# A change to a kernel

A Trainium2 kernel in raw Bass. Each change is traced through the code before it is run; then its result is given, and at the end why.

## The inputs

From the reference program:

~~~python
D_MODEL = 1024
BATCH = 1
SEQ = 256
DEPTH = 2
N_MIXERS = 2
CONV_CHANNELS = D_MODEL
CONV_WIDTH = 31
HEAD_DIM = 64
HEADS_PER_GROUP = 4
DILATION_PAIRS = ((128, 1), (512, 4), (2048, 16))
N_GROUPS = len(DILATION_PAIRS)
N_HEADS = N_GROUPS * HEADS_PER_GROUP
D_ATTN = N_HEADS * HEAD_DIM
N_BUCKETS = 32
REL_MAX_DISTANCE = 2048
D_FF = -(-8 * D_MODEL // (3 * 256)) * 256
EPS = 1e-6
N_CONV_LAYERS = (DEPTH + 1) // 2
N_ATTN_LAYERS = DEPTH // 2
NEG_INF = -1e30
N_EVEN = (DEPTH + 1) // 2
N_ODD = DEPTH // 2
A_HEADS = D_MODEL // (4 * HEAD_DIM)
B_HEADS = D_MODEL // (2 * HEAD_DIM)
IDX_HEADS = 8
IDX_DIM = 64
TOPK_MAX = 256
C_HEADS = D_MODEL // HEAD_DIM
C_KV_HEADS = C_HEADS // 4
WINDOW = 128
FFN_HIDDEN = ((8 * D_MODEL // 3 + 255) // 256) * 256
Q_BLOCK = 128
NORM_EPS = 1e-6
EVEN_COLS = sum(EVEN_SIZES)
ODD_SIZES = (C_HEADS * HEAD_DIM, C_KV_HEADS * HEAD_DIM, C_KV_HEADS * HEAD_DIM)
ODD_COLS = sum(ODD_SIZES)
_drawn_inputs = setup_inputs
def setup_inputs(seed=0):
    out = dict(first_inputs(seed))
    for name, value in second_inputs(seed + 1).items():
        if name != "x":
            out[name + "_2"] = value
    return out
def setup_inputs(seed=0):
    import zlib
    import numpy as np
    out = dict(_drawn_inputs(seed))
    spreads = {}
    factors = {'conv_b_pw1': 4.965,
     'conv_b_dw': 2.94,
     'conv_ln_b': 5.83,
     'conv_b_pw2': 3.888,
     'norm_mix_2': 3.503,
     'norm_ffn_2': 7.197,
     'qn_a_2': 8.0,
     'kn_a_2': 8.0,
     'lam_q1_2': 4.285,
     'lam_k1_2': 3.817,
     'lam_q2_2': 8.0,
     'lam_k2_2': 8.0,
     'subln_a_2': 8.0,
     'qn_b_2': 8.0,
     'kn_b_2': 8.0,
     'qn_c_2': 106.715,
     'kn_c_2': 150.932,
     'sinks_c_2': 200.0}
    for name, (base, spread) in spreads.items():
        noise = np.random.default_rng([zlib.crc32(name.encode()), seed]).standard_normal(out[name].shape)
        drawn = base * np.exp(spread * noise) if base else spread * noise
        out[name] = __import__('jax').numpy.asarray(drawn.astype(out[name].dtype))
    for name, factor in factors.items():
        out[name] = (out[name] * factor).astype(out[name].dtype)
    return out
~~~

## The kernel

This version passes the check below. Parts that the changes do not touch are left out, as marked.

~~~python
from contextlib import ExitStack
import numpy as np
import concourse.bass as bass
from concourse import mybir
F32 = mybir.dt.float32
F32R = mybir.dt.float32r
ALU = mybir.AluOpType
ACT = mybir.ActivationFunctionType
AX = mybir.AxisListType
P = 128
T = 256
D = 1024
KD = 8
KF = 22
EPS = 1e-6
UW = T + 28
TW = T + 64
# ... lines 18 to 22 left out
RING = 6
LOOK = RING - 1
# ... lines 25 to 43 left out
DILATED = (0, 6, 2, 8, 4, 10, 1, 7, 3, 9, 5, 11, 12, 14, 16, 13, 15, 17)
# ... lines 45 to 56 left out
PRODUCTS = [
# ... lines 58 to 67 left out
PROD = {p.name: p for p in PRODUCTS}
def number_products():
    block = slot = mm = 0
    bank_slot, unit_mm = {}, {}
    for p in PRODUCTS:
        p.first_slot, p.block, p.slot, p.bank, p.before, p.tile_mm, p.tile_unit = slot, {}, {}, {}, {}, {}, {}
        for nt in range(p.tiles):
            n = 2 if nt in p.double else 0 if nt - 1 in p.double else 1
            p.slot[nt] = tuple(range(slot, slot + n))
            for s in p.slot[nt]:
                p.bank[s] = p.banks[(s - p.first_slot) % len(p.banks)]
                p.before[s] = bank_slot.get(p.bank[s])
                bank_slot[p.bank[s]] = s
            slot += n
        p.slots = slot - p.first_slot
        p.first_block = block
        for nt, kt in p.seq:
            p.block[nt, kt] = block
            block += 1
        total = sum(q.tiles * q.kts for q in PRODUCTS)
        for nt, kt in p.seq:
# ... lines 89 to 91 left out
            last = b % BLK == BLK - 1 or b == total - 1
            for s in p.slot[nt]:
                if last or kt == p.order[-1]:
                    mm += 1
                if kt == p.order[-1]:
                    p.tile_mm[s] = mm
            if last:
                unit_mm[b // BLK] = mm
            if kt == p.order[-1]:
                p.tile_unit[nt] = b // BLK
    return block, slot, unit_mm
N_BLOCKS, N_SLOTS, UNIT_MM = number_products()
N_UNITS = -(-N_BLOCKS // BLK)
def first_unit(name):
    return PROD[name].first_block // BLK
def split_to(name, nt):
    return min(PROD[name].tile_unit[nt] + LOOK, N_UNITS - 1)
# ... lines 109 to 113 left out
ADA_UNTIL = (("gu0", 17), ("dn0", 27), ("mixd", 35), ("gu1", 52), ("dn1", 62), ("mixe", 68), ("gu2", 87), ("dn2", N_ADA))
ADA_ENDS = {"gu0": "dn0", "dn0": "mixd", "mixd": "gu1", "gu1": "dn1", "dn1": "mixe", "mixe": "gu2", "gu2": "dn2", "dn2": "mixo"}
def number_ada():
    steps, n = {}, 0
    for name, until in ADA_UNTIL:
        a, b = first_unit(name) + LOOK, first_unit(ADA_ENDS[name]) + LOOK
# ... lines 120 to 127 left out
FFN_SLOTS = [(f"{a}{f}", nt) for f in range(4) for a, n in (("gu", 44), ("dn", 8)) for nt in range(n)]
def number_sums():
    at, b = {}, 0
    for name, nt in FFN_SLOTS:
        upto = low_to(name, nt - 1 if name == "dn2" and nt else nt)
        done = sum(k for v, k in ADA_AFTER.items() if v <= upto)
# ... lines 134 to 146 left out
AFTER_E = {
    3: [("const", 0)], 13: [("gain", 0), ("index", 0)], 14: [("index", 1)], 15: [("index", 2)],
# ... lines 149 to 166 left out
    22: [("fact", 4), ("exp", 5), ("score", 5)], 23: [("fact", 5)], 24: [("turn", 8), ("score", 6)],
    25: [("turn", 9), ("exp", 6)], 26: [("turn", 10), ("fact", 6), ("score", 7)],
    27: [("weigh", 4), ("turn", 11), ("exp", 7)], 28: [("weigh", 5), ("turn", 12), ("fact", 7)],
    29: [("turn", 13)], 30: [("weigh", 6), ("turn", 14), ("turn", 15)], 31: [("weigh", 7)]}
NORM_SET = (1, 1, 0, 0, 1, 1, 0, 0)
# ... lines 172 to 179 stand in the diff
def rows64(h):
    return slice(64 * (h % 2), 64 * (h % 2) + 64)
def kind_e(c):
    return "value" if c == 22 or 8 <= c < 12 else "query" if c < 4 or 12 <= c < 16 else "key" if c < 17 else "plain"
def kind_o(c):
    return "value" if c >= 10 else "query" if c < 8 else "key"
class Tiles:
    def __init__(self, cols_, kind, before=None):
        self.kind = [kind(c) for c in cols_]
        n = dict(before.total) if before else {"query": 0, "key": 0, "value": 0, "plain": 0, "norm": 0, "bank": 0}
        self.no, self.norm, self.bank = [], [], []
# ... lines 191 to 197 left out
        self.total = n
# ... lines 199 to 225 left out
    def wait_ge(self, sem, value):
        if self.had.get(sem.num, 0) < value:
            self.had[sem.num] = value
            self.e.wait_ge(sem, value)
    def then_inc(self, ins, sem, by=1):
        self.n[sem.num] = self.n.get(sem.num, 0) + by
        self.own = (sem, self.n[sem.num])
        ins.then_inc(sem, by)
    def settle(self):
        self.wait_ge(*self.own)
class Signals:
    def __init__(self, new):
        self.vec, self.vecb, self.k128 = new("vec"), new("vecb"), new("k128")
        self.xs = [new(f"xs{i}") for i in range(len(X_PARTS))]
        self.row, self.kdist, self.wq, self.koh = new("row"), new("kdist"), new("wq"), new("koh")
        self.rel, self.kmask, self.bd, self.out = new("rel"), new("kmask"), new("bd"), new("out")
        self.raw = [new(f"raw{i}") for i in range(RAW)]
        self.ara = [new(f"ara{i}") for i in range(ARAW)]
        self.uw = [new(f"uw{i}") for i in range(3)]
        self.ur = [new(f"ur{i}") for i in range(3)]
        self.tb = [new(f"tb{i}") for i in range(2)]
        self.be = [new(f"be{i}") for i in range(2)]
        self.bo = [new(f"bo{i}") for i in range(3)]
        self.hi, self.lo, self.mm, self.ev = new("hi"), new("lo"), new("mm"), new("ev")
        self.hi0, self.lo0 = new("hi0"), new("lo0")
        self.hh, self.hl = new("hh"), new("hl")
        self.sq, self.sqa, self.tot = new("sq"), new("sqa"), new("tot")
        self.sq2, self.sqa2, self.tot2 = new("sq2"), new("sqa2"), new("tot2")
        self.sd, self.rst, self.twa, self.twb, self.xf = new("sd"), new("rst"), new("twa"), new("twb"), new("xf")
# ... lines 255 to 260 stand in the diff
        self.lnt, self.lnx, self.lnq, self.lnf, self.lns, self.lnh, self.lnl = (
            new("lnt"), new("lnx"), new("lnq"), new("lnf"), new("lns"), new("lnh"), new("lnl"))
        self.colt, self.colc, self.dsc, self.dmax, self.dex = new("colt"), new("colc"), new("dsc"), new("dmax"), new("dex")
        self.dlog, self.de1, self.dsh, self.dtr, self.dpt = new("dlog"), new("de1"), new("dsh"), new("dtr"), new("dpt")
        self.dwe, self.dhh, self.dhl = new("dwe"), new("dhh"), new("dhl")
        self.qsq, self.bon, self.b5, self.qex = new("qsq"), new("bon"), new("b5"), new("qex")
        self.kr, self.qf, self.kc, self.pl, self.vb = new("kr"), new("qf"), new("kc"), new("pl"), new("vb")
        self.gqk, self.lam, self.lamx, self.iw, self.esc = new("gqk"), new("lam"), new("lamx"), new("iw"), new("esc")
        self.relu, self.sco, self.top, self.sel = new("relu"), new("sco"), new("top"), new("sel")
        self.em, self.ex, self.efa, self.esp = new("em"), new("ex"), new("efa"), new("esp")
        self.etr, self.b6, self.ewe, self.b7 = new("etr"), new("b6"), new("ewe"), new("b7")
        self.dsq, self.dno, self.dln, self.yhh, self.yhl = new("dsq"), new("dno"), new("dln"), new("yhh"), new("yhl")
        self.sk, self.osc, self.om, self.oex, self.ofa = new("sk"), new("osc"), new("om"), new("oex"), new("ofa")
        self.osp, self.otr, self.opt, self.owe, self.ohh, self.ohl = (
            new("osp"), new("otr"), new("opt"), new("owe"), new("ohh"), new("ohl"))
def program(nc, wall, ada, x_in, vec_in, wq_in, row_in, rel_in, k128, kdist, koh, kmask, kbias, scratch, uscr, out):
    with ExitStack() as ctx:
        S = Signals(lambda name: ctx.enter_context(nc.semaphore("s_" + name)))
# ... lines 279 to 283 left out
        X = sb("X", [P, KD, T])
# ... lines 285 to 288 left out
        HH = [sb(f"HH{i}", [P, KD, TW], F32R) for i in range(2)]
        HL = [sb(f"HL{i}", [P, KD, TW], F32R) for i in range(2)]
# ... lines 291 to 294 left out
        MOD, GM, FG, cond = sb("MOD", [P, 96]), sb("GM", [P, 4, 8]), sb("FG", [P, 8]), sb("cond", [P, 8])
        eps2, bcols = sb("eps2", [P, 2]), sb("bcols", [P, 8])
        epsb, epse = eps2[:, 0:1], eps2[:, 1:2]
        bcol = [bcols[:, i:i + 1] for i in range(8)]
        gqk, sc, rcol, lamt = sb("gqk", [P, 3]), sb("sc", [P, 8]), sb("rcol", [P, 2]), sb("lamt", [P, 2, 64])
        TMP = [sb(f"tmp{i}", [P, T]) for i in range(9)]
# ... lines 301 to 307 stand in the diff
            CV = sb("CV", [P, KD, T], F32, st)
            DG = [sb(f"DG{i}", [P, 32, 32], F32, st) for i in range(3)]
            UR = [sb(f"UR{i}", [P, 4, UW], F32, st) for i in range(3)]
            SQ8 = sb("SQ8", [P, KD, T], F32, st)
            id32, wq = sb("id32", [P, 32], F32, st), sb("wq", [P, KD, 32], F32, st)
            ohs, rels = sb("ohs", [32, NB], F32, st), sb("rels", [32, 12], F32, st)
# ... lines 314 to 337 left out
        with ExitStack() as st:
            sb("padg", [P, 16], F32, st)
            GH, GL = sb("GH", [P, KF, T], F32R, st), sb("GL", [P, KF, T], F32R, st)
# ... lines 341 to 350 left out
        def gain(i, nt):
            return (V("nm0", nt), V("nf0", nt), V("nm1", nt), V("nf1", nt), FG[:, nt:nt + 1], GM[:, 1, nt:nt + 1],
                    GM[:, 2, nt:nt + 1], GM[:, 3, nt:nt + 1])[i]
        def mod(l, i, nt):
            c = 48 * l + 8 * i + nt
            return MOD[:, c:c + 1]
        def slot_of(name, nt):
            return PROD[name].slot[nt][-1]
        def end_mm(name):
            return PROD[name].tile_mm[slot_of(name, PROD[name].tiles - 1 - (PROD[name].tiles - 2 in PROD[name].double))]
# ... lines 361 to 364 left out
        def norm_user(tiles, n):
            t = tiles if tiles is TE or n >= TE.total["norm"] else TE
            m = next(m for m, k in enumerate(t.kind) if k in ("query", "key") and t.norm[m] == n)
            return (S.qf, t.no[m] + 1) if t.kind[m] == "query" else (S.kr, t.no[m] + 1)
        def tile_end(tiles, m):
            n, k = tiles.no[m] + 1, tiles.kind[m]
# ... lines 371 to 378 stand in the diff
                    if before and nt == 0:
                        before(kt)
                    two = nt in p.double
                    u, c = divmod(p.block[nt, kt], BLK)
# ... lines 383 to 388 stand in the diff
                        pe.wait_ge(S.lo0, 1)
                    else:
                        pe.wait_ge(S.hi, u + 1)
                        pe.wait_ge(S.lo, u + 1)
                    for tt, s in enumerate(p.slot[nt]):
                        if kt == p.order[0] and p.before[s] is not None:
                            pe.wait_ge(S.ev, p.before[s] + 1)
                        ps = bank[p.bank[s]]
                        if two:
                            o, cols = ps[:, 0:2 * P], slice(tt * P, (tt + 1) * P)
                            mm = [(hh[:, kt, cols], wh), (hh[:, kt, cols], wl), (hl[:, kt, cols], wh)]
                        else:
                            o = ps[:, 0:width]
                            mm = [(wh, hh[:, kt, 0:width]), (wh, hl[:, kt, 0:width]), (wl, hh[:, kt, 0:width])]
                        for i, (l, r) in enumerate(mm):
                            ins = pe.e.matmul(o, l, r, start=(kt == p.order[0] and i == 0),
                                              stop=(kt == p.order[-1] and i == 2))
                        if last or kt == p.order[-1]:
                            pe.then_inc(ins, S.mm)
                    if kt == p.order[-1] and after:
                        after(nt)
                    if kt == p.order[3] and middle and (nt == 0 or nt >= p.lead):
                        middle(nt)
            def total(i):
                pe.wait_ge(S.k128, 48)
                pe.wait_ge(S.sqa, 6 * (i + 1))
                pe.e.matmul(bank[7][:, 0:T], ones[:, :], SQA[:, :], start=True, stop=False)
                pe.wait_ge(S.sq, 8 * (i + 1))
                pe.then_inc(pe.e.matmul(bank[7][:, 0:T], ones[:, :], SQB[:, :], start=False, stop=True), S.tot)
            def norm_ready(i):
                def ready(kt):
                    pe.wait_ge(S.hl, 8 * i + kt + 1)
                    if i >= 4:
                        pe.wait_ge(S.sh, 2 * (i - 3))
                return ready
# ... lines 424 to 438 left out
            def convolution():
# ... lines 440 to 452 left out
                def after(nt):
# ... lines 454 to 465 left out
                product("pw1", HH[NORM_SET[0]], HL[NORM_SET[0]], T, norm_ready(0), after,
                        lambda kt: total(0) if kt == KD - 1 else None)
# ... lines 468 to 472 left out
                pe.wait_ge(S.ev, PROD["pw1"].first_slot + PROD["pw1"].slots)
# ... lines 474 to 480 left out
                        pe.then_inc(shift, S.lnt)
                    pe.wait_ge(S.lnq, j + 1)
                    square = over_channels(bank[0], SQ8[:, j, :], j)
                pe.then_inc(square, S.lnt)
                product("pw2", HH[LN_SET], HL[LN_SET], T, lambda kt: pe.wait_ge(S.lnl, kt + 1))
# ... lines 486 to 495 stand in the diff
                pe.e.matmul(bk[:, 0:128], q[:, 0:128], k[:, 0:128], start=True, stop=True)
                return pe.e.matmul(bk[:, 128:384], q[:, 128:256], k[:, 0:256], start=True, stop=True)
            def turn(bk, s):
                for i in range(3):
                    ins = pe.e.transpose(bk[:, i * P:(i + 1) * P], s[:, i * P:(i + 1) * P], ident[:, :])
# ... lines 501 to 504 left out
            def dilated():
                def step(what, hs):
                    heads = (hs, hs + 4, hs + 8)
                    if what == "score":
                        for g, h in enumerate(heads):
                            n = 3 * hs + g
                            pe.wait_ge(S.ev, max(slot_of("mixd", DILATED.index(h // 2)), slot_of("mixd", DILATED.index(6 + h // 2))) + 1)
# ... lines 512 to 521 left out
                    if what == "weigh":
                        pe.wait_ge(S.dmax, 28)
                        pe.wait_ge(S.ev, PROD["mixd"].first_slot + PROD["mixd"].slots - (2 if hs < 2 else 0))
# ... lines 525 to 531 left out
                def after(nt):
                    if nt == 0:
                        total(2)
                    if nt == 11:
                        pe.wait_ge(S.rst, NORM_RST[2] + 1)
                        pe.wait_ge(S.dpt, 2)
                        for tt in range(2):
                            ins = pe.e.transpose(bank[7][:, tt * P:(tt + 1) * P], RST[NORM_RST[2] % 2][:, tt * P:(tt + 1) * P], ident[:, :])
# ... lines 540 to 544 left out
                def before(kt):
                    for w, hs in BEFORE_D.get(kt, ()):
                        step(w, hs)
                product("mixd", HH[NORM_SET[2]], HL[NORM_SET[2]], T, norm_ready(2), after)
                product("outd", HH[YD_SET], HL[YD_SET], T,
                        lambda kt: pe.wait_ge(S.dhl, 3 * (2 * (kt % 2) + 1) + kt // 2 + 1), None, before)
            def project(tiles, s):
# ... lines 552 to 557 left out
                if tiles.kind[m] == "value":
                    pe.wait_ge(S.vb, tiles.no[m] + 1)
                    for tt in range(2):
                        ins = pe.e.transpose(bank[5][:, tt * P:(tt + 1) * P], TM[m % 6][:, tt * P:(tt + 1) * P], ident[:, :])
                else:
                    pe.wait_ge(S.qsq, tiles.norm[m] + 1)
                    ins = pe.e.matmul(bank[5][:, 0:T], bones[:, :], TQ[tiles.norm[m] % 3][:, :], start=True, stop=True)
                pe.then_inc(ins, S.bon)
            def slotted(slot):
                def after(nt):
                    if nt == 1:
                        slot(2)
                    slot(2 * nt + 1)
                return dict(middle=lambda nt: slot(2 * nt), after=after)
# ... lines 572 to 575 left out
            def even():
                def score_bank(call):
                    n = SCORES_E.index(call)
                    if n < 2:
                        pe.wait_ge(S.ev, PROD["mixe"].first_slot)
# ... lines 581 to 627 left out
                def slot(s):
# ... lines 629 to 636 left out
                    if s == 16:
                        pe.wait_ge(S.twb, 1)
                        pe.wait_ge(S.sd, NORM_RST[4] + 2)
                    for w, k in AFTER_E.get(s, ()):
                        step(w, k)
                def ready(kt):
# ... lines 643 to 648 left out
            def odd():
                def step(what, hp):
                    if what == "score":
                        query_done(TO, hp)
                        key_done(TO, 8 + hp // 4)
                        for g in range(2):
                            n = 2 * hp + g
                            if n < 2:
                                pe.wait_ge(S.ev, PROD["mixo"].first_slot)
# ... lines 658 to 674 left out
                def slot(s):
# ... lines 676 to 678 left out
                    if s == 8:
                        pe.wait_ge(S.sd, NORM_RST[6] + 1)
# ... lines 681 to 683 left out
                product("outo", HH[YO_SET], HL[YO_SET], T, lambda kt: pe.wait_ge(S.ohl, kt + 1), None, lambda kt: slot(24 + kt))
# ... lines 685 to 692 left out
        def scalar_program():
            ac = Queue(nc.scalar)
            made = [0]
            def act(o, i, func, sem, **kw):
                ac.then_inc(ac.e.activation(o, i, func, **kw), sem)
            def load(o, i, sem):
                ac.then_inc(ac.e.dma_start(o, i), sem, 16)
            def highs(upto):
                for v in range(made[0], upto + 1):
                    ac.wait_ge(S.raw[v % RAW], 16 * (v // RAW + 1))
                    if v >= RING:
                        ac.wait_ge(S.mm, UNIT_MM[v - RING])
                    if v == 0:
                        f = FIRST_BLOCKS * P
                        act(whi[0][:, 0:f], raw[0][:, 0:f], ACT.Copy, S.hi0)
                        act(whi[0][:, f:], raw[0][:, f:], ACT.Copy, S.hi)
                        continue
                    act(whi[v % RING][:, :], raw[v % RAW][:, :], ACT.Copy, S.hi)
                made[0] = max(made[0], upto + 1)
            def streamed(i, nt):
                if i:
                    ac.wait_ge(S.ev, slot_of(NORM_OF[i], nt) + 1)
                else:
                    ac.wait_ge(S.xs[min(nt // 2, len(X_PARTS) - 1)], 16)
            def norm_high(i, nt):
                streamed(i, nt)
                if i:
                    ac.wait_ge(S.mm, end_mm(HH_BEFORE[i]))
# ... lines 721 to 743 left out
            def norm_root(i):
                ac.wait_ge(S.tot, i + 1)
                ac.wait_ge(S.eps, 2)
                k = NORM_RST[i]
                last = {2: "pw1", 4: "gu0", 5: "mixd", 7: "mixe", 9: "gu2"}.get(k)
                if last:
                    root(k, bank[7][:, 0:T], epsb, S.ev, PROD[last].first_slot + PROD[last].slots)
                elif k:
                    root(k, bank[7][:, 0:T], epsb, *((S.lnf, KD) if k == 3 else (S.xf, KD)))
                else:
                    root(k, bank[7][:, 0:T], epsb, None, 0)
# ... lines 755 to 765 left out
            def residual(name, i, before=None):
                p = PROD[name]
                for kt in p.order if before else ():
                    before(kt)
                    highs(min(p.block[0, kt] // BLK + LOOK, N_UNITS - 1))
                for nt in range(p.tiles):
                    highs(split_to(name, nt))
# ... lines 773 to 781 left out
            def inverse_root(o, src, scale):
                ac.wait_ge(S.eps, 2)
                act(o[:, :], src, ACT.Ln, S.sd, bias=epsb[:, 0:1], scale=scale)
                ac.settle()
                act(o[:, :], o[:, :], ACT.Exp, S.rst, scale=-0.5)
            def convolution():
# ... lines 788 to 800 left out
                def taps(j):
                    ac.wait_ge(S.cvt, j + 1)
                    ac.wait_ge(S.vecb, 16)
                    act(CV[:, j, :], bank[5 + j % 2][:, 0:T], ACT.Identity, S.cva, bias=V("bdw", j))
                for kt in range(KD):
                    norm_high(0, kt)
                    if kt % 2:
                        highs(kt // 2)
                    for m in {3: (0, 1, 2), 5: (3, 4), 7: (5, 6, 7)}.get(kt, ()):
                        square(0, m)
                for nt in range(16):
                    highs(at_first(split_to("pw1", nt), nt))
# ... lines 813 to 819 left out
                    if nt % 2 == 0:
                        ac.wait_ge(S.ev, slot_of("pw1", nt) + 1)
                        act(TMP[nt % 8][:, :], TMP[nt % 8][:, :], ACT.Sigmoid, S.sig, bias=V("bp1", 8 + nt // 2))
# ... lines 823 to 840 left out
                for kt in range(KD):
                    ac.wait_ge(S.lnf, kt + 1)
                    act(SQ8[:, kt, :], CV[:, kt, :], ACT.Silu, S.lns, bias=V("lnb", kt))
                    ac.settle()
                    act(HH[LN_SET][:, kt, 0:T], SQ8[:, kt, :], ACT.Copy, S.lnh)
# ... lines 846 to 867 stand in the diff
            def dilated():
                def step(what, hs):
                    heads = (hs, hs + 4, hs + 8)
                    ST = aST[hs % 2]
                    if what == "exp":
                        ac.wait_ge(S.dmax, 7 * hs + 7)
                        for g in range(3):
                            for i, (a, b) in enumerate(QB):
                                act(aS[hs % 2][:, g, a:b], aS[hs % 2][:, g, a:b], ACT.Exp, S.dex, scale=1.0,
                                    bias=ST[:, 1, 2 * g + i:2 * g + i + 1], accum_out=ST[:, 2, 2 * g + i:2 * g + i + 1])
# ... lines 878 to 888 left out
                    if what == "weigh":
                        ac.wait_ge(S.mm, end_mm("gu0"))
                        for g, h in enumerate(heads):
                            ac.wait_ge(S.dwe, 3 * hs + max(g, 1) + 1)
                            act(HH[YD_SET][rows64(h), h // 2, 0:T], bank[4 + g // 2][rows64(h), g % 2 * T:g % 2 * T + T],
                                ACT.Copy, S.dhh)
                for nt in range(18):
                    if nt - 1 in PROD["mixd"].double:
                        continue
                    highs(split_to("mixd", nt))
                    if nt == 0:
                        norm_root(2)
# ... lines 901 to 903 left out
                def before(kt):
                    for w, hs in BEFORE_D.get(kt, ()):
                        step(w, hs)
                residual("outd", 3, before)
            def project(tiles, name, s, gain, outs):
                k = tiles.kind
                m = (s - 6) // 2
                if s % 2 == 0 and 0 <= m < len(k) and k[m] == "key":
                    ac.wait_ge(S.kr, tiles.no[m] + 1)
                    for rs, o in outs(m):
                        ins = ac.e.activation(o, TM[m % 6][rs, :], ACT.Copy, scale=gain(m)[rs, :])
                    ac.then_inc(ins, S.kc)
                m = (s - 4) // 2
                if s % 2 == 0 and 0 <= m < len(k) and k[m] != "plain":
# ... lines 918 to 920 left out
                    else:
                        q = TQ[tiles.norm[m] % 3]
                        act(q[:, :], bank[5][:, 0:T], ACT.Ln, S.b5, bias=epsb[:, 0:1], scale=1.0 / 64)
# ... lines 924 to 926 left out
                if s % 2 and 0 <= m < len(k):
                    t, b = TM[m % 6], bcol[m % 6]
                    ac.wait_ge(S.ev, slot_of(name, m) + 1)
                    if k[m] == "plain":
                        act(outs(m), t[:, :], ACT.Identity, S.pl, bias=b[:, 0:1])
                    elif k[m] == "value":
                        act(t[:, :], t[:, :], ACT.Identity, S.vb, bias=b[:, 0:1])
                    else:
# ... lines 935 to 937 left out
                        act(TQ[n % 3][:, :], t[:, :], ACT.Square, S.qsq, bias=b[:, 0:1])
            def even():
# ... lines 940 to 950 left out
                def step(what, k):
# ... lines 952 to 960 left out
                    if what in ("dexp", "sexp"):
                        j = item(what, k)
                        ac.wait_ge(S.em, 5 * j + 5)
                        for g in range(2):
                            for i, (a, b) in enumerate(QB):
                                act(eS[j % 3][:, g, a:b], eS[j % 3][:, g, a:b], ACT.Exp, S.ex, scale=0.125,
                                    bias=eST[j % 3][:, 1, 2 * g + i:2 * g + i + 1],
# ... lines 968 to 990 left out
                def slot(s):
# ... lines 992 to 1006 left out
            def odd():
# ... lines 1008 to 1016 left out
                def step(what, hp):
                    if what == "exp":
                        ac.wait_ge(S.om, 7 * hp + 7)
                        ST = oST[hp % 3]
                        for g in range(2):
                            for i, (a, b) in enumerate(QB):
                                act(oS[hp % 3][:, g, a:b], oS[hp % 3][:, g, a:b], ACT.Exp, S.oex, scale=0.125,
                                    bias=ST[:, 1, 2 * g + i:2 * g + i + 1], accum_out=ST[:, 2, 2 * g + i:2 * g + i + 1])
# ... lines 1025 to 1030 left out
                    if what == "weigh":
                        ac.wait_ge(S.mm, end_mm("gu2"))
                        ac.wait_ge(S.owe, hp + 1)
                        act(HH[YO_SET][:, hp, 0:T], bank[7][:, 0:T], ACT.Copy, S.ohh)
                def slot(s):
# ... lines 1036 to 1054 left out
        def vector_program():
# ... lines 1056 to 1061 left out
            def stt(o, a, s, b, op, op2, sem):
                dv.then_inc(dv.e.scalar_tensor_tensor(out=o, in0=a, scalar=s, in1=b, op0=op, op1=op2), sem)
# ... lines 1064 to 1080 left out
            def lows(upto):
                for v in range(made[0], upto + 1):
                    if v == 0:
                        f = FIRST_BLOCKS * P
                        dv.wait_ge(S.hi0, 1)
                        tt(wlo[0][:, 0:f], raw[0][:, 0:f], whi[0][:, 0:f].bitcast(F32), ALU.subtract, S.lo0)
                        dv.wait_ge(S.hi, 1)
                        tt(wlo[0][:, f:], raw[0][:, f:], whi[0][:, f:].bitcast(F32), ALU.subtract, S.lo)
                        continue
                    dv.wait_ge(S.hi, v + 1)
                    tt(wlo[v % RING][:, :], raw[v % RAW][:, :], whi[v % RING][:, :].bitcast(F32), ALU.subtract, S.lo)
                    for _ in range(ADA_AFTER.get(v, 0)):
                        ada_step()
                made[0] = max(made[0], upto + 1)
            def norm_low(i, nt):
                dv.wait_ge(S.hh, 8 * i + nt + 1)
                stt(HL[NORM_SET[i]][:, nt, 0:T], X[:, nt, :], gain(i, nt), HH[NORM_SET[i]][:, nt, 0:T].bitcast(F32),
                    ALU.mult, ALU.subtract, S.hl)
            def inverse(k):
                dv.wait_ge(S.sd, k + 1)
                dv.then_inc(dv.e.reciprocal(RST[k % 2][:, :], RST[k % 2][:, :]), S.rst)
            def ended(name, nt, at=0):
                p = PROD[name]
                s = p.slot[nt][at]
                dv.wait_ge(S.mm, p.tile_mm[s])
                return bank[p.bank[s]]
            def rooted(name):
                k = NORM_RST[{"pw1": 0, "gu0": 1, "mixd": 2, "gu1": 3, "mixe": 4, "gu2": 5, "mixo": 6, "gu3": 7}[name]]
                dv.wait_ge(S.rst, 7 if name == "mixe" else k + 1)
                return RST[k % 2]
            def shift(i):
                c = {4: 0, 5: 24, 6: 48, 7: 72}[i]
                src = MOD[:, c:c + 8].unsqueeze(2).broadcast_to([P, KD, 2])
                hh, hl = HH[NORM_SET[i]][:, :, T:T + 2], HL[NORM_SET[i]][:, :, T:T + 2]
                dv.wait_ge(S.mm, end_mm(HH_BEFORE[i]))
                dv.wait_ge(S.amod, {4: 1, 5: 2, 6: 4, 7: 5}[i])
                dv.then_inc(dv.e.tensor_copy(hh, src), S.sh)
# ... lines 1118 to 1131 left out
            def residual(name, i, scale, op, before=None):
                p = PROD[name]
                if i is not None and i >= 4:
                    shift(i)
                for kt in p.order if before else ():
                    before(kt)
                    lows(min(p.block[0, kt] // BLK + LOOK, N_UNITS - 1) - 1)
                for nt in range(p.tiles):
                    if p.kts > KD or nt < p.tiles - 2:
                        lows(low_to(name, nt))
                    if i is not None and nt:
                        norm_low(i, nt - 1)
                    ps = ended(name, nt)
# ... lines 1145 to 1150 left out
                    else:
                        dv.wait_ge(S.hl, 8 * j + nt + 1)
                    stt(X[:, nt, :], ps[:, 0:T], scale(nt), X[:, nt, :], op, ALU.add, S.ev)
                    if i is not None and nt == p.tiles - 1:
                        norm_low(i, nt)
                    if nt == p.tiles - 1:
                        lows(low_to(name, nt))
                    turned_sums(name, nt)
            def convolution():
# ... lines 1160 to 1164 left out
                for kt in range(KD):
                    norm_low(0, kt)
                    if kt % 2:
                        lows(kt // 2)
# ... lines 1169 to 1173 left out
                for nt in range(16):
                    lows(at_first(low_to("pw1", nt), nt))
# ... lines 1176 to 1179 left out
                    n, t = nt // 2, TMP[nt % 8]
                    ps = ended("pw1", nt)
                    if nt >= 8:
                        dv.wait_ge(S.u, n - 3)
                    tt(t[:, :], ps[:, 0:T], rooted("pw1")[:, :], ALU.mult, S.ev)
                    if nt % 2:
                        dv.wait_ge(S.sig, n + 1)
                        dv.wait_ge(S.ev, nt + 1)
                        dv.wait_ge(S.uz, 2)
                        stt(U[:, n, 30:30 + T], t[:, :], V("bp1", n), TMP[(nt - 1) % 8][:, :], ALU.add, ALU.mult, S.u)
                        dv.wait_ge(S.wq, 16)
                        dv.wait_ge(S.id32, 3)
                        if nt == 15:
                            dv.wait_ge(S.cva, SHIFT + 1)
                            for kt in range(SHIFT):
                                tt(CV[:, kt, :], CV[:, kt, :], SQB[:, :], ALU.subtract, S.lnx)
# ... lines 1196 to 1200 left out
                for kt in range(SHIFT, KD):
                    dv.wait_ge(S.cvt, kt + 1)
                    stt(CV[:, kt, :], bank[5 + kt % 2][:, 0:T], V("bdw", kt), SQB[:, :], ALU.add, ALU.subtract, S.lnx)
                def centred(kt):
# ... lines 1205 to 1207 left out
                    stt(CV[:, kt, :], bank[7][:, 0:T], -1.0 / D, CV[:, kt, :], ALU.mult, ALU.add, S.lnx)
                dv.wait_ge(S.lnt, 3)
                dv.wait_ge(S.lnq, KD + 1)
                stt(SQA[:, :], bank[0][:, 0:T], 1.0 / D, SQB[:, :], ALU.mult, ALU.subtract, S.lnv)
                for kt in range(3):
                    centred(kt)
                for kt in range(KD + 2):
                    if kt < KD:
                        dv.wait_ge(S.rst, 2)
                        dv.wait_ge(S.lnx, KD + kt + 1)
                        stt(CV[:, kt, :], CV[:, kt, :], V("lng", kt), RST[1][:, :], ALU.mult, ALU.mult, S.lnf)
                    if kt + 3 < KD:
                        centred(kt + 3)
                    if kt >= 2:
                        dv.wait_ge(S.lnh, kt - 1)
                        tt(HL[LN_SET][:, kt - 2, 0:T], SQ8[:, kt - 2, :], HH[LN_SET][:, kt - 2, 0:T].bitcast(F32),
                           ALU.subtract, S.lnl)
# ... lines 1225 to 1241 stand in the diff
                        dv.wait_ge(S.ev, slot_of(name, s - 1) + 1)
                        if f >= 2:
# ... lines 1244 to 1250 stand in the diff
                            t, b = TG[N % 3], bcol[N % 2]
                            dv.wait_ge(S.gl, max(N - 2, 0))
                            if f >= 2:
# ... lines 1254 to 1269 stand in the diff
                    dv.settle()
                    c = VCOL["fin"]
                    tt(FG[:, :], GM[:, 0, :], vec[:, c:c + 8], ALU.mult, S.gn)
                if f == 2:
                    gains(1, 0)
                residual(f"dn{f}", i + 1 if f < 3 else None, scale, ALU.mult)
            def scored(o, m, bk, bias, sem):
                for i, (a, b) in enumerate(QB):
                    dv.then_inc(dv.e.tensor_tensor_reduce(o[:, a:b], bk[:, a:b], bias[:, a:b], 1.0, -3e38, ALU.add, ALU.max,
                                                          m[:, i:i + 1]), sem)
            def dilated():
                def step(what, hs):
# ... lines 1282 to 1297 left out
                    if what == "log":
# ... lines 1299 to 1306 left out
                        tt(by_group(E1), by_group(LSE), GMX.unsqueeze(1).broadcast_to([P, 3, 2]), ALU.subtract, S.dlog)
# ... lines 1308 to 1321 left out
                    if what == "weigh":
                        for g, h in enumerate(heads):
                            dv.wait_ge(S.dhh, 3 * hs + max(g, 1) + 1)
                            tt(HL[YD_SET][rows64(h), h // 2, 0:T], bank[4 + g // 2][rows64(h), g % 2 * T:g % 2 * T + T],
                               HH[YD_SET][rows64(h), h // 2, 0:T].bitcast(F32), ALU.subtract, S.dhl)
                p, place = PROD["mixd"], 0
                for nt in range(18):
                    if nt - 1 in p.double:
                        continue
                    lows(low_to("mixd", nt))
                    if nt == 0:
                        inverse(NORM_RST[2])
                    for w, hs in AFTER_D.get(nt, ()):
                        step(w, hs)
                    if nt == 0:
                        dv.wait_ge(S.mm, end_mm("dn0"))
                    if nt in p.double:
                        for at in range(2):
                            ps = ended("mixd", nt, at)
                            dv.wait_ge(S.colc, 1)
                            ts(aV[:, at, place * P:(place + 2) * P], ps[:, 0:2 * P], rcol[:, at:at + 1], None, ALU.mult, None, S.ev)
                        place += 2
                    else:
                        ps, c = ended("mixd", nt), DILATED[nt]
                        o = aQ[:, c, :] if c < 6 else aK[:, c - 6, :]
                        stt(o, ps[:, 0:T], 1.0 if c < 6 else 0.125, rooted("mixd")[:, :], ALU.mult, ALU.mult, S.ev)
# ... lines 1348 to 1350 left out
                def before(kt):
                    for w, hs in BEFORE_D.get(kt, ()):
                        step(w, hs)
                residual("outd", 3, lambda nt: 1.0, ALU.mult, before)
            def project(tiles, s, out_of):
                m, k = (s - 5) // 2, tiles.kind
                if s % 2 and 0 <= m < len(k) and k[m] in ("query", "key"):
                    t, b, q = TM[m % 6], bcol[m % 6], TQ[tiles.norm[m] % 3]
                    dv.wait_ge(S.qex, tiles.norm[m] + 1)
                    if k[m] == "query":
                        stt(out_of(m), t[:, :], b[:, 0:1], q[:, :], ALU.add, ALU.mult, S.qf)
                    else:
                        stt(t[:, :], t[:, :], b[:, 0:1], q[:, :], ALU.add, ALU.mult, S.kr)
            def taken(tiles, name, m):
                ps = ended(name, m)
# ... lines 1366 to 1368 left out
                dv.then_inc(dv.e.tensor_copy(bcol[m % 6][:, :], ps[:, T:T + 1]), S.ev)
            def even():
                def step(what, k):
                    if what == "const":
# ... lines 1373 to 1378 left out
                        dv.then_inc(dv.e.tensor_reduce(sc[:, 0:2], lamt[:, :, :], AX.X, ALU.add), S.lam)
# ... lines 1380 to 1428 left out
                    if what == "sscore":
# ... lines 1430 to 1435 left out
                        for i, (a, b) in enumerate(QB):
                            dv.then_inc(dv.e.tensor_reduce(M[:, i:4:2], s3[:, :, a:b], AX.X, ALU.max), S.em)
# ... lines 1438 to 1463 left out
                def slot(s):
# ... lines 1465 to 1474 left out
                    if s in (5, 7, 9, 11):
                        for kt in (s - 5, s - 4):
                            dv.wait_ge(S.rst, 7)
                            dv.wait_ge(S.sq2, kt + 1)
                            dv.wait_ge(S.hl, 8 * 4 + kt + 1)
# ... lines 1480 to 1486 left out
            def odd():
                def step(what, hp):
                    s2, ST = oS[hp % 3], oST[hp % 3]
                    M, NM, DEN, FA, SE = (ST[:, i, :] for i in range(5))
                    if what == "const":
                        gains(1, 1)
                        tt(gqk[:, 2:3], V("qnc"), V("knc"), ALU.mult, S.gqk)
                        dv.wait_ge(S.mm, end_mm("dn2"))
# ... lines 1495 to 1519 left out
                def slot(s):
# ... lines 1521 to 1597 left out
        def sync_program():
# ... lines 1599 to 1616 left out
            def lows(upto):
                for v in range(stepped[0], upto + 1):
                    while loaded[0] <= v + RAW and loaded[0] < N_UNITS:
                        load_unit()
                    for _ in range(ADA_AFTER.get(v, 0)):
                        if not ada_loaded[0]:
                            sp.wait_ge(S.bd, 16)
                            sp.wait_ge(S.lnl, KD)
                            for _ in range(ARAW):
                                load_ada()
                        load_ada()
                stepped[0] = max(stepped[0], upto + 1)
# ... lines 1629 to 1651 left out
            for nt in tiles("pw1"):
# ... lines 1653 to 1658 left out
            def load_tb(hs):
                if hs < 2:
                    sp.wait_ge(S.mm, end_mm("dn0"))
# ... lines 1662 to 1670 left out
            for nt in tiles("mixd"):
# ... lines 1672 to 1677 left out
            def load_be(hd):
                if hd < 2:
                    sp.wait_ge(S.mm, end_mm("dn1"))
# ... lines 1681 to 1686 left out
            for nt in tiles("mixe"):
# ... lines 1688 to 1693 left out
            def load_bo(hp):
                if hp < 3:
                    sp.wait_ge(S.mm, end_mm("dn2"))
# ... lines 1697 to 1702 left out
            for nt in tiles("mixo"):
# ... lines 1704 to 1709 left out
            for kt in range(KD):
                sp.wait_ge(S.ev, slot_of("dn3", kt) + 1)
# ... lines 1712 to 1753 left out
    I = {k: np.asarray(v) for k, v in inputs.items()}
# ... lines 1755 to 1813 left out
~~~

## The check

Each version is built for the chip and then run in the instruction-level simulator with its race detector on. The run must end, and the outputs must be finite and agree with the reference within bounds. A version can fail by a data race, a semaphore race, a deadlock, NaN or inf, wrong values, a read of memory that it has not written, or a refusal by the build. The simulator fills memory that was never written with NaN and refuses most reads of bytes that still belong to an earlier tile.

## Change 1, to the kernel above

~~~diff
--- before.py
+++ after.py
@@ -172,8 +172,17 @@
 NORM_RST = (0, 2, 3, 4, 5, 7, 8, 9)
 LN_SET, YD_SET, YE_SET, YO_SET = 0, 1, 0, 1
 NORM_OF = {1: "pw2", 2: "dn0", 3: "outd", 4: "dn1", 5: "oute", 6: "dn2", 7: "outo"}
-HH_BEFORE = {1: "pw1", 2: "pw2", 3: "mixd", 4: "outd", 5: "mixe", 6: "oute", 7: "mixo"}
+HH_BEFORE = {1: "pw1", 2: "pw2", 3: "mixd", 4: "outd", 5: "mixe", 6: "gu2", 7: "mixo"}
 FFN_NORM = (1, 3, 5, 7)
+NORMED = {2: 6, 3: 6}
+NORMED_PUT = {2: "oute", 3: "outo"}
+TOTAL_AT = 4
+def normed(f, nt):
+    return f in NORMED and nt >= NORMED[f]
+def plain_pairs(f, m):
+    return sum(1 for g in range(f + 1) for i in range(KF if g < f else m + 1) if not normed(g, 2 * i))
+def normed_tiles(f, kt):
+    return KD * sum(1 for g in NORMED if g < f) + kt + 1
 SLOPE_S = [-8.0 * 2.0 ** -(h + 1.0) for h in range(8)]
 QB = ((0, 128), (128, 384))
 ALLP = slice(0, P)
@@ -255,6 +264,7 @@
         self.ada, self.asum, self.arow, self.atr = new("ada"), new("asum"), new("arow"), new("atr")
         self.amod, self.sh, self.gn, self.cond = new("amod"), new("sh"), new("gn"), new("cond")
         self.silu, self.gm, self.gh, self.gl = new("silu"), new("gm"), new("gh"), new("gl")
+        self.nx, self.nhh, self.nhl = new("nx"), new("nhh"), new("nhl")
         self.eps, self.id32, self.uz, self.dg, self.sig, self.u = new("eps"), new("id32"), new("uz"), new("dg"), new("sig"), new("u")
         self.relm, self.bv, self.cvt, self.cva, self.lnp, self.lnv = (
             new("relm"), new("bv"), new("cvt"), new("cva"), new("lnp"), new("lnv"))
@@ -301,7 +311,7 @@
         TN = [sb(f"tn{i}", [P, T]) for i in range(2)]
         TS = [sb(f"ts{i}", [P, T]) for i in range(2)]
         TG, TU = TMP[0:3], TMP[3:5]
-        TM, TQ = TMP[0:6], TMP[6:9]
+        TM, TQ, TX = TMP[0:6], TMP[6:9], TMP[5:9]
         bank = [ctx.enter_context(nc.psum_tensor(f"ps{i}", [P, 512], F32)) for i in range(8)]
         with ExitStack() as st:
             U = sb("U", [P, KD, 31 + T], F32, st)
@@ -371,8 +381,8 @@
             return {"query": (S.qf, n), "key": (S.kc, n), "plain": (S.pl, n), "value": (S.bon, tiles.bank[m] + 1)}[k]
         def tensor_program():
             pe = Queue(nc.tensor)
-            def product(name, hh, hl, width, ready, after=None, before=None, middle=None):
-                p = PROD[name]
+            def product(name, hh, hl, width, ready, after=None, before=None, middle=None, later=None):
+                p, tokens = PROD[name], (hh, hl, width, ready)
                 for nt, kt in p.seq:
                     if nt - 1 in p.double:
                         continue
@@ -383,6 +393,7 @@
                     c1 = c + 2 if two else c + 1
                     last = c1 == BLK or p.block[nt, kt] + two == N_BLOCKS - 1
                     wh, wl = whi[u % RING][:, c * P:c1 * P], wlo[u % RING][:, c * P:c1 * P]
+                    hh, hl, width, ready = later[1:] if later and nt >= later[0] else tokens
                     ready(kt)
                     if u == 0 and c < FIRST_BLOCKS:
                         pe.wait_ge(S.hi0, 1)
@@ -486,10 +497,15 @@
             def feed_forward(f):
                 i = FFN_NORM[f]
                 def after(nt):
-                    if nt == 0:
+                    if nt == 0 and f not in NORMED:
                         total(i)
                     sums(f"gu{f}", nt)
-                product(f"gu{f}", HH[NORM_SET[i]], HL[NORM_SET[i]], T + 2 if f >= 2 else T, norm_ready(i), after)
+                def before(kt):
+                    if kt == TOTAL_AT and f in NORMED:
+                        total(i)
+                other = 1 - NORM_SET[i]
+                later = (NORMED[f], HH[other], HL[other], T, lambda kt: pe.wait_ge(S.nhl, normed_tiles(f, kt))) if f in NORMED else None
+                product(f"gu{f}", HH[NORM_SET[i]], HL[NORM_SET[i]], T + 2 if f >= 2 else T, norm_ready(i), after, before, None, later)
                 product(f"dn{f}", GH, GL, T, lambda kt: pe.wait_ge(S.gl, KF * f + kt + 1),
                         lambda nt: sums(f"dn{f}", nt))
             def scores(bk, q, k):
@@ -846,22 +862,41 @@
                 residual("pw2", 1)
                 act(cond[:, :], vec[:, VCOL["c"]:VCOL["c"] + 8], ACT.Silu, S.cond)
             def feed_forward(f):
-                i, name = FFN_NORM[f], f"gu{f}"
+                i, name, p = FFN_NORM[f], f"gu{f}", PROD[f"gu{f}"]
+                def normed_high(kt):
+                    ac.wait_ge(S.nx, normed_tiles(f, kt))
+                    ac.wait_ge(S.mm, end_mm(NORMED_PUT[f]))
+                    act(HH[1 - NORM_SET[i]][:, kt, 0:T], TX[kt % 4][:, :], ACT.Identity, S.nhh, bias=mod(f - 2, 3, kt))
                 for s in range(2 * KF + 2):
+                    if s == 0 and f in NORMED:
+                        highs(first_unit(name) + LOOK)
+                        norm_root(i)
                     if s < 2 * KF:
                         highs(split_to(name, s))
-                    if s == 0:
+                    if s == 0 and f not in NORMED:
                         norm_root(i)
                     m = s // 2
+                    if f in NORMED and 1 <= s <= KD // 2:
+                        normed_high(2 * s - 2)
+                        normed_high(2 * s - 1)
                     if s % 2 and m >= 1:
                         N = KF * f + m - 1
-                        ac.wait_ge(S.gm, N + 1)
+                        if normed(f, 2 * m - 2):
+                            ac.wait_ge(S.ev, slot_of(name, 2 * m - 1) + 1)
+                        else:
+                            ac.wait_ge(S.gm, plain_pairs(f, m - 1))
                         act(GH[:, m - 1, :], TG[N % 3][:, :], ACT.Copy, S.gh)
                     if s % 2 and m < KF:
                         N = KF * f + m
-                        ac.wait_ge(S.ev, slot_of(name, 2 * m) + 1)
-                        act(TG[N % 3][:, :], TG[N % 3][:, :], ACT.Silu, S.silu,
-                            bias=bcol[N % 2][:, 0:1] if f >= 2 else 0.0)
+                        if normed(f, 2 * m):
+                            gate = p.slot[2 * m][0]
+                            ac.wait_ge(S.mm, p.tile_mm[gate])
+                            ac.wait_ge(S.gl, N - 2)
+                            act(TG[N % 3][:, :], bank[p.bank[gate]][:, 0:T], ACT.Silu, S.silu)
+                        else:
+                            ac.wait_ge(S.ev, slot_of(name, 2 * m) + 1)
+                            act(TG[N % 3][:, :], TG[N % 3][:, :], ACT.Silu, S.silu,
+                                bias=bcol[N % 2][:, 0:1] if f >= 2 else 0.0)
                     if s < 2 * KF:
                         sums(name, s)
                 residual(f"dn{f}", i + 1 if f < 3 else None)
@@ -1225,17 +1260,37 @@
                 residual("pw2", 1, lambda nt: V("bp2", nt), ALU.add)
             def feed_forward(f, scale):
                 i, name = FFN_NORM[f], f"gu{f}"
+                def normed_scaled(kt):
+                    if kt >= 4:
+                        dv.wait_ge(S.nhl, normed_tiles(f, kt - 4))
+                    stt(TX[kt % 4][:, :], X[:, kt, :], gain(i, kt), rooted(name)[:, :], ALU.mult, ALU.mult, S.nx)
+                def normed_low(kt):
+                    other = 1 - NORM_SET[i]
+                    dv.wait_ge(S.nhh, normed_tiles(f, kt))
+                    stt(HL[other][:, kt, 0:T], TX[kt % 4][:, :], mod(f - 2, 3, kt), HH[other][:, kt, 0:T].bitcast(F32),
+                        ALU.add, ALU.subtract, S.nhl)
                 for s in range(2 * KF + 3):
+                    if s == 0 and f in NORMED:
+                        lows(first_unit(name) + LOOK - 1)
+                        inverse(NORM_RST[i])
+                        normed_scaled(0)
+                        normed_scaled(1)
                     if s < 2 * KF:
                         lows(low_to(name, s))
-                    if s == 0:
+                    if s == 0 and f not in NORMED:
                         inverse(NORM_RST[i])
+                    if f in NORMED and 1 <= s <= KD // 2:
+                        for kt in (2 * s, 2 * s + 1):
+                            if kt < KD:
+                                normed_scaled(kt)
+                        normed_low(2 * s - 2)
+                        normed_low(2 * s - 1)
                     if s % 2 == 0 and s >= 4:
                         m = s // 2 - 2
                         N = KF * f + m
                         dv.wait_ge(S.gh, N + 1)
                         tt(GL[:, m, :], TG[N % 3][:, :], GH[:, m, :].bitcast(F32), ALU.subtract, S.gl)
-                    if s % 2 == 0 and 2 <= s <= 2 * KF:
+                    if s % 2 == 0 and 2 <= s <= 2 * KF and not normed(f, s - 2):
                         N = KF * f + s // 2 - 1
                         g, u = TG[N % 3], TU[N % 2]
                         dv.wait_ge(S.silu, N + 1)
@@ -1244,7 +1299,13 @@
                             stt(g[:, :], u[:, :], bcol[2 + N % 2][:, 0:1], g[:, :], ALU.add, ALU.mult, S.gm)
                         else:
                             tt(g[:, :], u[:, :], g[:, :], ALU.mult, S.gm)
-                    if s < 2 * KF:
+                    if s < 2 * KF and normed(f, s):
+                        if s % 2:
+                            N = KF * f + s // 2
+                            g, ps = TG[N % 3], ended(name, s)
+                            dv.wait_ge(S.silu, N + 1)
+                            dv.then_inc(dv.e.tensor_tensor(g[:, :], ps[:, 0:T], g[:, :], ALU.mult), S.ev, 2)
+                    elif s < 2 * KF:
                         N = KF * f + s // 2
                         ps = ended(name, s)
                         if s % 2 == 0:
@@ -1254,16 +1315,15 @@
                                 dv.wait_ge(S.silu, N - 1)
                         else:
                             t, b = TU[N % 2], bcol[2 + N % 2]
-                            dv.wait_ge(S.gm, max(N - 1, 0))
+                            if N:
+                                dv.wait_ge(S.gm, plain_pairs(f, s // 2 - 2) if s >= 4 else plain_pairs(f - 1, KF - 1) if f else 0)
                         if f >= 2:
                             dv.e.tensor_tensor(t[:, :], ps[:, 0:T], rooted(name)[:, :], ALU.mult)
                             dv.then_inc(dv.e.tensor_copy(b[:, :], ps[:, T:T + 1]), S.ev)
                         else:
                             tt(t[:, :], ps[:, 0:T], rooted(name)[:, :], ALU.mult, S.ev)
+                    if s < 2 * KF:
                         turned_sums(name, s)
-                    if s == 2 * KF + 2:
-                        m = KF - 1
-                        N = KF * f + m
                 if f == 1:
                     gains(0, 0)
                     gains(0, 1)
~~~

### Trace

Step 1. Hunks in order.
- Constants: `HH_BEFORE[6]` goes from "oute" to "gu2". New names are `NORMED`, `NORMED_PUT`, `TOTAL_AT = 4`, `normed`, `plain_pairs`, `normed_tiles`.
- Signals: three semaphores, `nx`, `nhh`, `nhl`.
- Buffers: `TX = TMP[5:9]`, aliasing TM[5] and all of TQ.
- `product`: a `later` argument switches operands, width and `ready` from a tile on.
- Tensor `feed_forward`: `total(i)` (bank 7) moves to kt 4 of tile 0. Tiles from 6 on read the other HH/HL set at width T.
- Scalar: root moved forward; `normed_high` writes HH[other]; Silu of a normed gate reads PSUM; the GH waits change.
- Vector: `normed_scaled` and `normed_low`; `gm` is skipped for normed pairs; one multiply raises `ev` by 2; the TU wait is recounted; a dead tail is removed.

Step 2. Which sets are touched? NORM_SET = (1,1,0,0,1,1,0,0). For f=2, i=5, own set 1, other set 0. Set 0 was last read by oute (YE_SET=0), and `ac.wait_ge(S.mm, end_mm(NORMED_PUT[f]))` waits for that. For f=3, i=7, own set 0, other set 1; outo reads set 1, and the same line waits for its end. The DVE write to HL[other] follows `nhh`, which follows that wait.

Step 3. Who overwrites the other set later? Norm 6 writes set 0 during dn2, and gu2 now reads set 0 until its last tile. `HH_BEFORE[6]` = "gu2" covers `norm_high(6)` and `shift(6)`. YO writes to set 1 wait for `end_mm("gu2")` already. Norm 7 writes set 0 and waits for mixo, the later reader. No stale guard remains.

Step 4. Values. A plain tile computes (W·(X·gain))·rst plus the bias from the shift column. A normed tile feeds X·gain·rst + shift. `shift(5)` uses column 24 and `mod(0,3,kt)` gives 0+24+kt; `shift(7)` uses 72 and `mod(1,3,kt)` gives 48+24+kt. They agree. High is Identity(TX+bias) in F32R and low is (TX + mod) − high, with a [P,1] scalar. Silu without bias is then right, and the up half takes `ps[:, 0:T]` directly.
Is MOD visible to ACT? ACT waits for `nx`, which DVE raises after `shift(i)` waited for `amod`.

Step 5. TX ring, f=2. DVE s=0: scaled 0,1 (nx 1,2). ACT s=1: high 0,1. DVE s=1: scaled 2,3, then low 0,1 after nhh 1,2. DVE s=2: scaled 4,5 wait nhl 1,2, already raised by its own s=1. DVE s=3: scaled 6,7 wait nhl 3,4 from s=2. DVE s=4: low 6,7. For f=3, `normed_tiles` starts at 8+1, matching 8 increments from f=2. ACT s=2 needs nx 3,4, issued at DVE s=1 before that trip's wait for high 0,1. The two queues do not cross.
Does TX hit live data? TG is TMP[0:3] and TU is TMP[3:5], so they are disjoint. TM[5] and TQ belong to mixe or mixo, whose results feed oute or outo; DVE has waited for that product's mm. Any other TMP user in left-out lines cannot be judged.

Step 6. Does the early root deadlock? ACT does `highs(first_unit(name) + LOOK)`, DVE `lows(first_unit(name) + LOOK - 1)`, then both depend on `total(i)` at kt 4. The last high needs UNIT_MM[first_unit-1], complete with the preceding product. PE must have the units before kt 4. If `p.seq` interleaves six leading tiles, that is 24 blocks; a BLK of 6 or more fits within first_unit+4. BLK and `seq` are left out, so this stays a small risk. `total` also waits for `sq` and `sqa`, but the printed part of feed_forward issues no square.

Step 7. Is bank 7 free at kt 4? Its attention readers make YE/YO values, which PE awaited through `yhl`, `b7` or `ohl` before oute or outo finished. The product banks held open then must not include 7. The bank list is left out.

Step 8. `ev` accounting. At s=6 (normed gate) DVE raises nothing; at s=7 it raises 2. With first slot F, ev is F+6 after tile 5 and F+8 after s=7. PE's wait for gate bank reuse, F+7, passes only at F+8. By then DVE had waited for silu N+1, so ACT's read of the gate bank is over. ACT's GH wait `slot_of(name, 2 * m - 1) + 1` is F+8 for pair 3. PE writes the up tile without needing the gate's release, provided there are at least two banks. Is an increment of 2 legal? The Trainium skill's key constraints say that compute semaphores increment by 1, yet its DMA page has larger completion values supplied by the sequencer. `then_inc` takes `by`, and no printed line refuses it. This is the main build risk.

Step 9. TG ring. Silu of pair N waits for `gl` ≥ N−2, so pair N−3 has been read. First normed pair: N=47 needs gl 45, raised at DVE s=4 for pair 44. ACT is then at s=7, and its GH copy for pair 44 was at s=3. DVE s=7 waits silu 48, from ACT s=7. GL of pair 47 comes at s=10 after gh 48, from ACT s=9. Last: pair 65 has Silu at ACT s=43, GH at s=45, GL at DVE s=46; the loops run to 45 and 46.

Step 10. `gm` counts. f=0 and f=1 give 44. f=2 adds three at s=2,4,6; s=8 is skipped as `normed(2,6)`. `plain_pairs(2,0..2)` is 45..47 and f=3 gives 48..50. TU: f=1, s=1 waits for 22, all of f=0 issued earlier on DVE. f=2, s=5 waits for 45, issued at s=2. f=3, s=1 waits for 47. None exceeds what the same queue has already issued.

Step 11. RST[1], k=7, is read by scaled and plain tiles of gu2. Root k=9 waits for all of gu2's `ev`, raised later on DVE. After the reciprocal, `rooted` waits for `rst` 8 before `normed_scaled(0)`, as the Vector page requires for a same-engine read after a write.

Step 12. `product`: `later[1:]` has four members matching the unpacking, and `tokens` keeps the originals for tiles below 6. PE's `nhl` wait stands before every kt of a later tile. Low follows high through `nhh`, so both operands are covered. Tiles 6 on wait for DVE s=1..4, which need only tiles 0..4.

Step 13. No printed line yields a certain fault. The riskiest new access is ACT's direct read of the gate bank. It is closed by `ac.wait_ge(S.mm, p.tile_mm[gate])` before it, and by DVE's silu wait before the double `ev` increment after it. The remaining doubts are the increment of 2, the unseen BLK against the early total, the unseen bank list, and hidden users of TMP[5:9]. The forecast is a pass.

Verdict before the run: it passes the check (chance of passing: 77 in 100).

### Result

The version passed the check. It also gave the right result on a Trainium2 chip.

## Why change 1 passed

A near version failed with a data race:

~~~text
RaceCondition: Single-core race (core 0)
WRITE(tmp5) without proper synchronization with prior op READ(tmp5) which is DVE instruction #1087, but this WRITE is only synchronized with DVE instructions through #1080.
Prior Instruction I-15653 : DVE TensorScalarPtr wait:S[s_nhh]>=1 out=[dt.float32r@HL0_set:[[2560, 128], [1, 256]]] in=[dt.float32@tmp5_set:[[256, 128], [1, 256]], dt.float32@MOD_set+24:[[96, 128], [1, 1]], dt.float32@HH0_set:[[2560, 128], [1, 256]]] op0=AluOpType.add reverse0=False op1=AluOpType.subtract reverse1=False apply_transpose=False is_tensor_scalar_addr=False is_scalar_tensor_tensor=True is_tensor_tensor_scan=False negate_second_output=False  update:S[s_nhl]++1
[cut]
~~~

From that version to this one:

~~~diff
--- before.py
+++ after.py
@@ -1262,4 +1262,6 @@
                 i, name = FFN_NORM[f], f"gu{f}"
                 def normed_scaled(kt):
+                    if kt >= 4:
+                        dv.wait_ge(S.nhl, normed_tiles(f, kt - 4))
                     stt(TX[kt % 4][:, :], X[:, kt, :], gain(i, kt), rooted(name)[:, :], ALU.mult, ALU.mult, S.nx)
                 def normed_low(kt):
~~~

The easiest break is the four-tile ring `TX = TMP[5:9]`. `normed_scaled(4)` writes `TX[0]`, which is `tmp5`. One trip earlier `normed_low(0)` read the same tile on the same DVE queue.

The near version lacked `dv.wait_ge(S.nhl, normed_tiles(f, kt - 4))`. Its message names the reader: I-15653, DVE #1087, waiting `s_nhh>=1`, reading `tmp5` and `MOD` at +24, writing `HL0`, raising `s_nhl`. That is `normed_low(0)` of f=2. The write was synchronized with DVE only through #1080. The message does not print the writer; likely it is `normed_scaled(4)`.

With the wait, the write of kt 4 needs nhl 1, and those of kt 5, 6, 7 need 2, 3, 4; in f=3 the values are 9 to 12. `normed_low` also waited for `nhh`, so ACT's read of the tile is covered as well.

The rule comes from the message: program order on DVE does not count as synchronization for reuse of a tile. The Trainium skill's Vector page measures only a same-engine read after a write, so whether the near version would go wrong on the chip is not run.

The direct gate read holds through `ac.wait_ge(S.mm, p.tile_mm[gate])` and the silu wait before `S.ev, 2`.

The trace in hindsight. Step 5 decided it: it traced the nhl wait for each reused tile. It treated that wait as a deadlock question ("already raised by its own s=1") and never said that it orders a DVE write after a DVE read. Step 13 then ranked the gate bank as riskiest.

Step 12's "which need only tiles 0..4" holds as an upper bound: `normed_low(6)` and `normed_low(7)` come before `ended(name, 4)`, so the tile evacuations before them are only 0 to 3.

The pass settles the increment of 2, the early `total` against BLK, bank 7, and hidden users of `TMP[5:9]`. Steps 5, 6 and 7 left the last three to unprinted lines, and step 8 left the increment open; step 6 guessed the interleave and BLK.

To carry over. When a change adds a small ring written and read by the same Vector queue, check that each reuse has a wait that covers the last reader, or an explicit drain, even where queue order seems to give it.
